# A change to a kernel

A Trainium2 kernel in Tile. Each change is traced through the code before it is run; then its result is given, and at the end why.

## The inputs

From the reference program:

~~~python
D_MODEL = 1024
BATCH = 1
SEQ = 256
DEPTH = 2
HEAD_DIM = 64
A_HEADS = 8
A_KV = 2
B_HEADS = 8
B_KV = 2
C_HEADS = 16
D_FF = 2816
GRID_W = 64
Q_BLOCK = 128
WINDOW = 128
NA_KH = 8
NA_KW = 16
ROPE_THETA = 10000.0
EPS = 1e-6
EVEN_IN = (A_HEADS + 2 * A_KV + B_HEADS + 2 * B_KV) * HEAD_DIM
EVEN_OUT = (A_HEADS + B_HEADS) * HEAD_DIM
ODD_IN = 3 * C_HEADS * HEAD_DIM
ODD_OUT = C_HEADS * HEAD_DIM
NEG_INF = -1e30
DEPTH_2 = 1
N_ATTN_HEADS = 8
ATTN_HEAD_DIM = 64
ATTN_WIDTH = N_ATTN_HEADS * ATTN_HEAD_DIM
N_REC_HEADS = 4
REC_HEAD_DIM = 128
REC_WIDTH = N_REC_HEADS * REC_HEAD_DIM
D_MIX = ATTN_WIDTH + REC_WIDTH
IN_COLS = 3 * ATTN_WIDTH + N_ATTN_HEADS + 4 * REC_WIDTH
CONV_WIDTH = 3
FOX_BLOCK = 128
HGRN_CHUNK = 64
LN_EPS = 1e-5
RMS_EPS = 1e-6
DEEPNORM_ALPHA = (2.0 * DEPTH_2) ** 0.25
DEEPNORM_BETA = (8.0 * DEPTH_2) ** -0.25
_drawn_inputs = setup_inputs
def setup_inputs(seed=0):
    out = dict(first_inputs(seed))
    for name, value in second_inputs(seed + 1).items():
        if name != "x":
            out[name + "_2"] = value
    return out
def setup_inputs(seed=0):
    import zlib
    import numpy as np
    out = dict(_drawn_inputs(seed))
    spreads = {}
    factors = {'a_q_norm': 6.509,
     'a_k_norm': 7.196,
     'b_sink': 8.0,
     'c_rel_bias': 3.087,
     'fox_f_bias_2': 4.666,
     'fox_norm_g_2': 3.433,
     'hgrn_norm_g_2': 6.089,
     'ln_mix_b_2': 2.846,
     'conv_b_2': 8.0,
     'ln_ffn_b_2': 2.737}
    for name, (base, spread) in spreads.items():
        noise = np.random.default_rng([zlib.crc32(name.encode()), seed]).standard_normal(out[name].shape)
        drawn = base * np.exp(spread * noise) if base else spread * noise
        out[name] = __import__('jax').numpy.asarray(drawn.astype(out[name].dtype))
    for name, factor in factors.items():
        out[name] = (out[name] * factor).astype(out[name].dtype)
    return out
~~~

## The kernel

This version passes the check below. Parts that the changes do not touch are left out, as marked.

~~~python
import math
from contextlib import ExitStack, nullcontext
import numpy as np
import concourse.bass as bass
import concourse.tile as tile
from concourse import mybir
from concourse.masks import make_identity
F32 = mybir.dt.float32
F32R = mybir.dt.float32r
AF = mybir.ActivationFunctionType
ALU = mybir.AluOpType
AX = mybir.AxisListType
P = 128
T = 256
D = 1024
DFF = 2816
KD = D // P
KF = DFF // P
BLK = 1024
NSLOT = 23
LOOK = 6
NWB = 5
NRAW = 5
NC1 = 14
NC2 = 7
NDEF = 6
MF = 0
FB = 0
EP = 1
R1 = 1
R2 = 1
P0 = 5
P1 = 16
PM = 2
S1 = 5
B1 = 8
S2 = 5
B2 = 8
COLS = ["ffn1_norm0", "mix_norm0", "ffn2_norm0", "ffn1_norm1", "mix_norm1", "ffn2_norm1",
        "final_norm", "ln_emb_g", "ln_emb_b", "fox_g", "hgrn_g", "ln_mix_g", "ln_mix_b",
        "conv0", "conv1", "conv2", "convb"]
COLW = [8] * 9 + [4, 4, 8, 8] + [44] * 4
COLO = {n: int(sum(COLW[:i])) for i, n in enumerate(COLS)}
NCOL = int(sum(COLW))
def _cols(w, starts, width=P):
    return [w[:, s:s + width] for s in starts]
def _wt(w, c0):
    return w[:, c0:c0 + P].reshape(KD, P, P).transpose(1, 0, 2).reshape(1, P, BLK)
def _ws(w):
    n = w.shape[1]
    assert n == 512
    k = w.shape[0] // P
    return w.reshape(k // 2, 2, P, n).transpose(0, 2, 1, 3).reshape(k // 2, P, BLK)
def _wd(w):
    k, m = w.shape[0] // P, w.shape[1] // P
    t = w.reshape(k, P, m, P).transpose(2, 0, 1, 3).reshape(m * k // 8, 8, P, P)
    return t.transpose(0, 2, 1, 3).reshape(m * k // 8, P, BLK)
def _wo(w):
    h = w.shape[0] // 2
    return np.concatenate([_wd(w[:h]), _wd(w[h:])])
def _ffn_blocks(wg, wu, wd):
    out = []
    for i in range(KF):
        out += [_wt(wg, i * P), _wt(wu, i * P)]
    out.append(_wd(wd))
    return np.concatenate(out)
def stage_blocks(stage, a):
    if stage in ("ffn10", "ffn20", "ffn11", "ffn21"):
        n, l = stage[:4], int(stage[4])
        return _ffn_blocks(a[f"{n}_w_gate"][l], a[f"{n}_w_up"][l], a[f"{n}_w_down"][l])
    if stage == "mix0":
        w, wo = a["even_w_in"][0], a["even_w_out"][0]
        hs = [w[:, i * 64:(i + 1) * 64] for i in range(24)]
        qa, ka, va, qb, kb, vb = hs[:8], hs[8:10], hs[10:12], hs[12:20], hs[20:22], hs[22:24]
        cat = lambda l: np.concatenate(l, axis=1)
        wor = wo.reshape(2, 8, 64, D)[:, HORD].reshape(D, D)
        return np.concatenate([_ws(cat(ka + va + kb + vb)), _ws(cat([qa[i] for i in HORD])),
                               _ws(cat([qb[i] for i in HORD])), _wo(wor)])
    if stage == "mix1":
        w = a["odd_w_qkv"][0]
        out = [_ws(w[:, 2 * D:2 * D + 512]), _ws(w[:, 2 * D + 512:])]
        for t in range(KD):
            out += [_wt(w, t * P), _wt(w, D + t * P)]
        return np.concatenate(out + [_wo(a["odd_w_out"][0])])
    if stage == "mix2":
        w = a["w_in_2"][0]
        qa, ka, va, qr = 0, 512, 1024, 1544
        fr, ir, gr = 2056, 2568, 3080
        out = [_wt(w, qr + t * P) for t in range(4)]
        out += [_wt(w, ka + t * P) for t in range(2)]
        out += [_ws(w[:, fr:fr + 512]), _ws(w[:, ir:ir + 512])]
        out += [_wt(w, ka + t * P) for t in range(2, 4)]
        out += [_wt(w, qa + t * P) for t in range(4)]
        out += [_ws(w[:, va:va + 512]), _ws(w[:, gr:gr + 512])]
        wo = a["w_o_2"][0]
        return np.concatenate(out + [_wo(wo)])
    if stage == "ffn2":
        w, wd = a["w_up_2"][0], a["w_down_2"][0]
        out = []
        for i in range(KF):
            out += [_wt(w, i * P), _wt(w, DFF + i * P)]
        t = np.concatenate([wd[:, c:c + 256].reshape(KF, P, 256) for c in (512, 768)])
        t = t.reshape(KF // 2, 4, P, 256).transpose(0, 2, 1, 3).reshape(KF // 2, P, BLK)
        return np.concatenate(out + [_ws(wd[:, :512]), t])
    raise KeyError(stage)
HORD = [0, 4, 1, 5, 2, 6, 3, 7]
STAGE_NBLK = {"ffn10": 66, "ffn20": 66, "ffn11": 66, "ffn21": 66, "mix0": 20, "mix1": 32, "mix2": 36, "ffn2": 66}
def _rope_tables():
    f = np.float32
    def cs(pos, dim):
        inv = (f(10000.0) ** (-np.arange(0, dim, 2, dtype=f) / f(dim))).astype(f)
        ang = (pos.astype(f)[:, None] * inv[None, :]).astype(f)
        return np.cos(ang).astype(f), np.sin(ang).astype(f)
    pos = np.arange(T)
    cr, sr = cs(pos // 64, 32)
    cc, sc = cs(pos % 64, 32)
    c1, s1 = cs(pos, 64)
    ca = np.concatenate([cr, cr, cc, cc], 1)
    sa = np.concatenate([-sr, sr, -sc, sc], 1)
    cb = np.concatenate([c1, c1], 1)
    sb = np.concatenate([-s1, s1], 1)
    t = np.stack([ca, sa, cb, sb], 1).reshape(2, P, 4 * 64)
    return np.ascontiguousarray(t.transpose(1, 0, 2)).reshape(P, 512)
def _band_mask():
    q, k = np.arange(T)[:, None], np.arange(T)[None, :]
    m = np.where(np.abs(q - k) <= 128, 0.0, -1e30).astype(np.float32)
    return np.ascontiguousarray(m.reshape(2, P, T).transpose(1, 0, 2)).reshape(P, 512)
def mix0_inputs(a):
    sw = np.concatenate([np.arange(16, 32), np.arange(16), np.arange(48, 64), np.arange(32, 48)])
    g = [a["a_q_norm"][0], a["a_q_norm"][0][sw], a["a_k_norm"][0], a["a_k_norm"][0][sw]]
    g = np.concatenate(g + [a["b_sink"][0][HORD]])
    return {"m0tab": np.concatenate([_rope_tables(), _band_mask()], 1),
            "m0row": np.ascontiguousarray(np.broadcast_to(g, (P, g.size)))}
def col_inputs(a):
    c = lambda v: v.reshape(-1, P).T
    return np.ascontiguousarray(np.concatenate([
        c(a["ffn1_norm"][0]), c(a["mix_norm"][0]), c(a["ffn2_norm"][0]),
        c(a["ffn1_norm"][1]), c(a["mix_norm"][1]), c(a["ffn2_norm"][1]),
        c(a["final_norm"]), c(a["ln_emb_g_2"]), c(a["ln_emb_b_2"]),
        c(a["fox_norm_g_2"][0]), c(a["hgrn_norm_g_2"][0]),
        c(a["ln_mix_g_2"][0]), c(a["ln_mix_b_2"][0]),
        c(a["conv_w_2"][0, 0]), c(a["conv_w_2"][0, 1]), c(a["conv_w_2"][0, 2]),
        c(a["conv_b_2"][0])], axis=1))
def mix1_inputs(a):
    c, w = np.arange(64)[:, None], np.arange(64)[None, :]
    cs = np.clip(c - 8, 0, 48)
    m = np.where((w >= cs) & (w < cs + 16), 0.0, -1e30).astype(np.float32)
    mask = np.tile(m, (2, 4))
    q, k = np.arange(T)[:, None], np.arange(T)[None, :]
    ri = k // 64 - q // 64 + 7
    ci = np.clip(k % 64 - q % 64 + 15, 0, 30)
    b = a["c_rel_bias"][0][:, ri, ci].reshape(KD, 2, 2, P, T)
    return {"m1mask": mask, "m1bias": np.ascontiguousarray(b.transpose(0, 3, 1, 2, 4)).reshape(KD, P, BLK)}
LEVELS = [64, 32, 16, 8, 4, 2, 1]
# ... lines 155 to 170 left out
def ffn2_inputs(a):
    return {"f2g": np.ascontiguousarray(a["ln_ffn_g_2"].reshape(1, D)),
            "f2b": np.ascontiguousarray(a["ln_ffn_b_2"].reshape(1, D))}
def host_arrays(a, stages):
    w = np.concatenate([stage_blocks(s, a) for s in stages])
    x = a["x"].reshape(T, KD, P).transpose(2, 1, 0)
    return {"wst": w, "xT": np.ascontiguousarray(x), "cols": col_inputs(a), **mix0_inputs(a), **mix1_inputs(a),
            **mix2_inputs(a), **ffn2_inputs(a)}
class K:
    def __init__(self, tc, ctx, aps, stages):
        self.tc, self.nc, self.aps, self.ctx = tc, tc.nc, aps, ctx
        pool = lambda n, b, **k: ctx.enter_context(tc.tile_pool(name=n, bufs=b, **k))
# ... lines 183 to 193 left out
    def slot(self, name, dt=F32, shape=(P, BLK)):
        t = self.sp.tile([P, BLK], dt, tag="slot", name=name, bufs=NSLOT)
        return t
    def tmp(self, tag, n, bufs=2, dt=F32):
        if n == T:
            return self.tp.tile([P, T], dt, tag="c1", name=tag, bufs=NC1)
        if n == 2 * T:
            return self.tp.tile([P, 2 * T], dt, tag="c2", name=tag, bufs=NC2)
        return self.tp.tile([P, n], dt, tag=tag, name=tag, bufs=bufs)
    def mm_ps(self):
        return self.pp.tile([P, 512], F32, tag="mm", name="mm", bufs=4)
    def six_ps(self):
        self.n6 = (self.n6 + 1) % 6
        return self.sc_ps() if self.n6 >= 4 else self.mm_ps()
    def sc_ps(self):
        return self.pp.tile([P, 512], F32, tag="sc", name="sc", bufs=2)
    def aux_ps(self):
        return self.pp.tile([P, 512], F32, tag="tr", name="aux", bufs=2)
    def load_unit(self, parts=1):
        if self.next_unit >= self.nblk:
            return
        u = self.next_unit
        self.next_unit += 1
        r = self.wp.tile([P, BLK], F32, tag="raw", name="raw", bufs=NRAW)
        n = BLK // parts
        for c in range(0, BLK, n):
            self.nc.sync.dma_start(out=r[:, c:c + n], in_=self.aps["wst"][u][:, c:c + n])
        self.raw[u] = r
    def load_late(self, out, src):
        with self.tc.issue_after(self.first_norm.ins):
            self.nc.gpsimd.dma_start(out=out, in_=src)
    def on_pool(self, b):
        n = b - (self.nblk - STAGE_NBLK["ffn2"])
        return P0 <= n < P1 and n % PM == 0
    def prep(self, parts=1):
# ... lines 229 to 233 left out
        wh = self.wp.tile([P, BLK], F32R, tag="wh", name="wh", bufs=NWB)
        wl = self.wp.tile([P, BLK], F32R, tag="wl", name="wl", bufs=NWB)
# ... lines 236 to 243 left out
    def block(self):
        b = self.cur
        self.cur += 1
        while self.next_prep < min(self.nblk, b + LOOK):
            self.prep()
        return self.ready.pop(b)
    def mm3(self, ps, wh, wl, xh, xl, first, last):
        mm = self.nc.tensor.matmul
        mm(ps, wh, xh, start=first, stop=False)
        mm(ps, wh, xl, start=False, stop=False)
        mm(ps, wl, xh, start=False, stop=last)
    def proj_t(self, ps):
        wh, wl = self.block()
        for k in range(KD):
            s = slice(k * P, (k + 1) * P)
            self.mm3(ps, wh[:, s], wl[:, s], self.xh(k), self.xl(k), k == 0, k == KD - 1)
    def proj_n(self, ps, after=None):
# ... lines 261 to 272 left out
    def mm3n(self, ps, xh, xl, wh, wl, first, last):
        mm = self.nc.tensor.matmul
        mm(ps, xh, wh, start=first, stop=False)
        mm(ps, xh, wl, start=False, stop=False)
        mm(ps, xl, wh, start=False, stop=last)
    def xh(self, k):
        return self.xht[k // 4][:, (k % 4) * T:(k % 4 + 1) * T]
    def xl(self, k):
        return self.xlt[k // 4][:, (k % 4) * T:(k % 4 + 1) * T]
    def x(self, k):
        return self.xt[:, k * T:(k + 1) * T]
    def col(self, n, j):
        o = COLO[n] + j
        return self.cols[:, o:o + 1]
    def setup(self):
        nc = self.nc
        self.xt = self.cp.tile([P, KD * T], F32, name="xt")
        self.cols = self.cp.tile([P, NCOL], F32, name="cols")
# ... lines 291 to 300 left out
        for _ in range(NRAW - 1):
            self.load_unit()
        self.ident = self.cp.tile([P, P], F32, name="ident")
        make_identity(nc, self.ident)
        nident = self.cp.tile([P, P], F32, name="nident")
        nc.vector.tensor_scalar(out=nident, in0=self.ident, scalar1=-1.0, scalar2=None, op0=ALU.mult)
        self.eye = {1.0: self.ident, -1.0: nident}
        self.ones = self.cp.tile([P, P], F32, name="ones")
        nc.vector.memset(self.ones, 1.0)
        self.eps = self.cp.tile([P, 3], F32, name="eps")
# ... lines 311 to 313 left out
    def norm_begin(self):
        self.xht = [self.slot(f"xh{i}", F32R) for i in range(2)]
        self.xlt = [self.slot(f"xl{i}", F32R) for i in range(2)]
# ... lines 317 to 330 left out
    def stat_cols(self, maps):
        ps = self.aux_ps()
        n = len(maps)
        for tt in range(2):
            for i, a in enumerate(maps):
                self.nc.tensor.matmul(ps[:, tt * n + i:tt * n + i + 1], a[:, tt * P:(tt + 1) * P],
                                      self.ones[:, 0:1], start=True, stop=True)
        return ps[:, :2 * n]
    def rsqrt(self, ss, scale, out, eps=0, ln=True):
        nc = self.nc
        n = out.shape[1]
        y, u, t = [self.tmp(f"nw{i}", 16, 3)[:, :n] for i in range(3)]
        nc.scalar.activation(u, ss, AF.Identity, scale=scale, bias=self.eps[:, eps:eps + 1])
        nc.scalar.activation(y, u, AF.Ln)
        self.last_exp = nc.scalar.activation(y, y, AF.Exp, scale=-0.5)
        nc.gpsimd.tensor_tensor(out=t, in0=y, in1=y, op=ALU.mult)
        nc.gpsimd.tensor_tensor(out=t, in0=t, in1=u, op=ALU.mult)
        nc.gpsimd.tensor_scalar(out=t, in0=t, scalar1=-0.5, scalar2=1.5, op0=ALU.mult, op1=ALU.add)
        nc.gpsimd.tensor_tensor(out=out, in0=t, in1=y, op=ALU.mult)
        return out
    def bcast_in(self, cols, sign=(1.0,)):
        dg = self.tmp("dg", len(cols) * T)
        for i, c in enumerate(cols):
            for tt in range(2):
                o = i * T + tt * P
                self.nc.scalar.activation(dg[:, o:o + P], self.eye[sign[i]], AF.Copy, scale=c[:, tt:tt + 1])
        return dg
    def bcast_out(self, dg, name):
        n = dg.shape[1]
        ps = self.aux_ps()
        self.nc.tensor.matmul(ps[:, :n], self.ones, dg, start=True, stop=True)
        out = self.tmp(name, n)
        self.nc.scalar.activation(out, ps[:, :n], AF.Copy)
        return out
    def bcast(self, cols, name):
        return self.bcast_out(self.bcast_in(cols), name)
    def norm_end(self, bcast=True):
        ss = self.stat_cols([self.acc])
        self.rcol = self.rsqrt(ss, 1.0 / D, self.tmp("rc", 2, 2))
        if bcast:
            self.rb = self.bcast([self.rcol], "rb")
    def ln_exp_tables(self):
        with self.tc.issue_after(self.last_act.ins):
            self.nc.scalar.preload_act_table_set("natural_log_exp_and_others")
    def ffn(self, next_gain):
# ... lines 376 to 398 left out
        for j in range(KD):
# ... lines 400 to 412 left out
            else:
                self.trans_tile(j)
    def head_scores(self, qT, kT, sc):
        ps = self.sc_ps().rearrange("p (a b) -> p a b", a=2)
        for qt in range(2):
            self.nc.tensor.matmul(ps[:, qt], qT[:, qt * P:(qt + 1) * P], kT, start=True, stop=True)
        return ps
    def head_exp(self, src, nm, den):
        nc = self.nc
        p = self.tmp("p", 2 * T).rearrange("p (a b) -> p a b", a=2)
        for qt in range(2):
            nc.scalar.activation(p[:, qt], src[:, qt], AF.Exp, bias=nm[:, qt:qt + 1],
                                 accum_out=den[:, qt:qt + 1])
        return p
    def head_norm(self, p, den):
        nc = self.nc
        rd = self.tmp("rd", 2, 3)
        nc.vector.reciprocal(rd, den)
        for qt in range(2):
            nc.vector.tensor_scalar(out=p[:, qt], in0=p[:, qt], scalar1=rd[:, qt:qt + 1],
                                    scalar2=None, op0=ALU.mult)
    def head_T(self, p):
        nc = self.nc
        ps = self.aux_ps().rearrange("p (a b) -> p a b", a=2)
        for qt in range(2):
            for kt in range(2):
                nc.tensor.transpose(ps[:, kt, qt * P:(qt + 1) * P], p[:, qt, kt * P:(kt + 1) * P], self.ident)
        pT = self.tmp("pT", 2 * T).rearrange("p (a b) -> p a b", a=2)
        nc.scalar.activation(pT, ps, AF.Copy)
        return pT
    def head_pv(self, po, pT, v, half):
        for kt in range(2):
            self.nc.tensor.matmul(po[half * 64:half * 64 + 64, :T], v[kt], pT[:, kt],
                                  start=kt == 0, stop=kt == 1)
    def split_tile(self, dh, dl, src):
        self.nc.scalar.activation(dh, src, AF.Copy)
        self.nc.vector.tensor_tensor(out=dl, in0=src, in1=dh.bitcast(F32), op=ALU.subtract)
# ... lines 450 to 471 left out
    def mix0(self, next_gain):
# ... lines 473 to 475 left out
        row = self.ap_.tile([P, 264], F32, tag="m0row", name="m0row", bufs=1)
# ... lines 477 to 486 left out
        CS = lambda n, tt: gq[:, n, tt]
        sink = row[:, 256:264]
        nsink = self.tmp("nsink", 8, 1)
        nc.vector.tensor_scalar(out=nsink, in0=sink, scalar1=-1.0, scalar2=None, op0=ALU.mult)
        def proj(dst, after=None):
            ps = [self.mm_ps() for _ in range(2)]
            for _ in self.proj_n(ps, after):
                pass
            for tt in range(2):
                nc.scalar.activation(dst[:, tt], ps[tt], AF.Copy, scale=self.rcol[:, tt:tt + 1])
        def rms(src, h, tagn):
            ss = self.tmp("ss" + tagn, 2 * h, 1)
            for tt in range(2):
                sq = self.tmp("w2", 512, 2)[:, :h * 64]
                nc.gpsimd.tensor_tensor(out=sq, in0=src[:, tt], in1=src[:, tt], op=ALU.mult)
                nc.vector.tensor_reduce(out=ss[:, tt * h:(tt + 1) * h],
                                        in_=sq.rearrange("p (h d) -> p h d", d=64), axis=AX.X, op=ALU.add)
            rr = self.rsqrt(ss, 1.0 / 64, self.tmp("rr" + tagn, 2 * h, 1))
            for tt in range(2):
                v = src[:, tt].rearrange("p (h d) -> p h d", d=64)
                nc.vector.tensor_tensor(out=v, in0=v, op=ALU.mult,
                                        in1=rr[:, tt * h:(tt + 1) * h].unsqueeze(2).to_broadcast([P, h, 64]))
        def rot(src, dst, h, n, sub):
            for tt in range(2):
                C, S = gq[:, n, tt, 0], gq[:, n, tt, 1]
# ... lines 512 to 519 left out
                SS = S.rearrange("p (g s d) -> p g s d", g=g, s=2).unsqueeze(1).to_broadcast([P, h, g, 2, sub // 2])
# ... lines 521 to 523 left out
                nc.vector.tensor_tensor(out=dst[:, tt], in0=dst[:, tt], in1=t, op=ALU.add)
        def tr(src, c0, dst, scale):
            ps = self.aux_ps().rearrange("p (a b) -> p a b", a=2)
            for tt in range(2):
                nc.tensor.transpose(ps[:, 0, tt * P:(tt + 1) * P], src[:, tt, c0:c0 + P], self.ident)
            nc.scalar.activation(dst, ps[:, 0], AF.Copy, scale=scale)
# ... lines 530 to 533 left out
        kT = self.slot("kT").rearrange("p (n c) -> p n c", n=4)
        qT = [self.slot(f"qT{i}").rearrange("p (n c) -> p n c", n=4) for i in range(2)]
        proj(kv, lambda: self.norm_end(False))
        ka, kb = kv[:, :, 0:128], kv[:, :, 256:384]
# ... lines 538 to 551 left out
        OH = lambda t: oh[t // 4][:, (t % 4) * T:(t % 4 + 1) * T]
        OL = lambda t: ol[t // 4][:, (t % 4) * T:(t % 4 + 1) * T]
        def soft_a(i, ps):
            nm, den = self.tmp("nm", 2, 3), self.tmp("den", 2, 3)
            nc.vector.tensor_reduce(out=nm, in_=ps, axis=AX.X, op=ALU.max, negate=True)
            p = self.head_exp(ps, nm, den)
            self.head_norm(p, den)
            return p
# ... lines 560 to 575 left out
        def head(b, t, half):
            r = slice(64 * half, 64 * half + 64)
            c = 128 + 256 * b + 64 * half
            return lambda: (qT[b][r, t], kT[r, b], [kv[:, kt, c:c + 64] for kt in range(2)], 4 * b + t, half)
        hs = [head(0, t, half) for t in range(4) for half in range(2)]
        for i, _ in enumerate(self.attention(hs, soft_a, OH, OL)):
# ... lines 582 to 587 left out
        for _ in self.out_half(OH, OL, 1, next_gain):
            pass
    def mix1(self, next_gain):
        nc = self.nc
        mask = self.ap_.tile([P, T], F32, tag="m1m", name="m1m", bufs=1)
        self.load_late(mask, self.aps["m1mask"])
        bias = {}
        def load_bias(t):
            b = self.slot("m1b")
            nc.gpsimd.dma_start(out=b, in_=self.aps["m1bias"][t])
            b3 = b.rearrange("p (n k) -> p n k", n=4)
            nc.gpsimd.tensor_tensor(out=b3, in0=b3, in1=mask.unsqueeze(1).to_broadcast([P, 4, T]), op=ALU.add)
            bias[t] = b3
# ... lines 601 to 612 left out
        OH = lambda t: oh[t // 4][:, (t % 4) * T:(t % 4 + 1) * T]
        OL = lambda t: ol[t // 4][:, (t % 4) * T:(t % 4 + 1) * T]
        qk = {}
        def qkproj():
            for t in range(KD):
                q, k = self.tmp("qT", T, 2), self.tmp("kT", T, 2)
                pq = self.mm_ps()[:, :T]
                yield from self.proj_t_steps(pq)
                nc.vector.scalar_tensor_tensor(out=q, in0=pq, scalar=0.125, in1=self.rb,
                                               op0=ALU.mult, op1=ALU.mult)
                pk = self.mm_ps()[:, :T]
                yield from self.proj_t_steps(pk)
                nc.vector.tensor_tensor(out=k, in0=pk, in1=self.rb, op=ALU.mult)
                qk[t] = (q, k)
# ... lines 627 to 642 left out
        def head(t, half):
            r = slice(64 * half, 64 * half + 64)
            c = (2 * t + half) % 8 * 64
            return lambda: (qk[t][0][r], qk[t][1][r], [v[t // 4][:, kt, c:c + 64] for kt in range(2)], t, half)
        main = qkproj()
        for _ in range(4):
# ... lines 649 to 651 left out
        self.interleave(main, att, stop_main=True)
        self.interleave(self.out_half(OH, OL, 0, None), att)
        self.norm_begin()
        for _ in self.out_half(OH, OL, 1, next_gain):
            pass
    def ln_begin(self):
        self.lacc = None
    def ln_tile(self, z, w):
        nc = self.nc
        if self.lacc is None:
            self.lacc = z, w
            return
        acc = self.tmp("lacc", 2 * T, 2)
        for i, v in enumerate((z, w)):
            nc.gpsimd.tensor_tensor(out=acc[:, i * T:i * T + T], in0=v, in1=self.lacc[i], op=ALU.add)
        self.lacc = acc[:, :T], acc[:, T:]
    def ln_end(self, eps, g, b, ndef, SPOS, BPOS):
# ... lines 669 to 671 left out
        with self.tc.manual_schedule(engines={mybir.EngineType.PE}):
# ... lines 673 to 682 left out
            A = self.rsqrt(q, 1.0, self.tmp("lA", 2, 2), eps)
# ... lines 684 to 700 left out
    def ln_apply(self, g, b, tiles):
        nc = self.nc
        for j in tiles:
            x = self.x(j)
            e = nc.gpsimd if j % 2 else nc.vector
            e.tensor_tensor(out=x, in0=self.mb, in1=x, op=ALU.subtract)
            e.tensor_tensor(out=x, in0=x, in1=self.nAb, op=ALU.mult)
            nc.scalar.activation(x, x, AF.Identity, scale=self.col(g, j), bias=self.col(b, j))
            nc.scalar.activation(self.xh(j), x, AF.Copy)
            nc.vector.tensor_tensor(out=self.xl(j), in0=x, in1=self.xh(j).bitcast(F32), op=ALU.subtract)
# ... lines 711 to 723 left out
    def def_tile(self, j, gain):
        nc = self.nc
        o = (j % 3) * 258
        h, l = self.dh[j // 3][:, o:o + T], self.dl[j // 3][:, o:o + T]
        nc.scalar.activation(h, self.x(j), AF.Copy, scale=gain)
        nc.vector.scalar_tensor_tensor(out=l, in0=self.x(j), scalar=gain, in1=h.bitcast(F32),
                                       op0=ALU.mult, op1=ALU.subtract)
    def def_proj(self, i):
        ps = self.six_ps()
        self.dps[i] = ps
        wh, wl = self.block()
        for k in range(KD):
            s = slice(k * P, (k + 1) * P)
            o = (k % 3) * 258
            self.mm3(ps[:, :258], wh[:, s], wl[:, s], self.dh[k // 3][:, o:o + 258],
                     self.dl[k // 3][:, o:o + 258], k == 0, k == KD - 1)
            if k % 2 == 1:
                yield i if k == KD - 1 else None
    def def_out(self, i):
        nc = self.nc
        ps = self.dps.pop(i)
        wb = self.tmp("wgb", 2, 4)
        nc.vector.tensor_copy(wb, ps[:, 256:258])
        v = self.tmp("dv", T)
        nc.vector.scalar_tensor_tensor(out=v, in0=self.mb, scalar=wb[:, 0:1], in1=ps[:, :T],
                                       op0=ALU.mult, op1=ALU.subtract)
        nc.gpsimd.tensor_tensor(out=v, in0=v, in1=self.nAb, op=ALU.mult)
        return v, wb[:, 1:2]
    def trans_tile(self, j):
        nc = self.nc
        if j == 0:
# ... lines 755 to 758 left out
            nc.vector.tensor_tensor(out=self.g2, in0=g, in1=g, op=ALU.mult)
            nc.vector.tensor_scalar(out=self.g2, in0=self.g2, scalar1=1e-5, scalar2=None, op0=ALU.add)
            nc.vector.tensor_tensor(out=self.gg, in0=g, op=ALU.mult,
                                    in1=self.cols[:, COLO["ln_emb_g"]:COLO["ln_emb_g"] + KD])
# ... lines 763 to 769 left out
    def trans(self):
        return self.ln_end(2, "ln_emb_g", "ln_emb_b", 6, S1, B1)
    def mix2(self, first):
        nc = self.nc
        ALPHA = 2.0 ** 0.25
        fa = self.ap_.tile([P, 64], F32, tag="m2fa", name="m2fa", bufs=1)
        self.load_late(fa, self.aps["m2fa"])
        fb = self.ap_.tile([P, 1], F32, tag="m2fb", name="m2fb", bufs=1)
        self.load_late(fb[:8], self.aps["m2fb"])
        tri = self.ap_.tile([P, P], F32, tag="m2tri", name="m2tri", bufs=1)
        self.load_late(tri, self.aps["m2tri"])
        msk = self.ap_.tile([P, BLK], mybir.dt.uint8, tag="m2msk", name="m2msk", bufs=1)
# ... lines 782 to 786 left out
        for tt in range(2):
            pf = self.slot("patf")
            nc.gpsimd.dma_start(out=pf, in_=self.aps["m2pat"][tt])
            pat.append((pf, self.slot("patr", F32R)))
        qrT = self.slot("qrT").rearrange("p (h t) -> p h t", h=4)
        for t in range(4):
            v, b = first[t]
            self.last_act = nc.scalar.activation(qrT[:, t], v, AF.Silu, bias=b)
        fq, fk = [self.slot(n).rearrange("p (h t) -> p h t", h=4) for n in ("fq", "fk")]
        for t in range(2):
            v, b = first[4 + t]
            nc.scalar.activation(fk[:, t], v, AF.Identity, bias=b)
        self.ln_exp_tables()
        with self.tc.issue_after(self.last_act.ins):
            for pf, pr in pat:
                nc.scalar.activation(pr, pf, AF.Copy)
        pat = [pr for _, pr in pat]
        ps = self.aux_ps()
        for k in range(KD):
            nc.tensor.matmul(ps[:8, :T], fa[:, k * 8:(k + 1) * 8], self.x(k), start=k == 0, stop=k == KD - 1)
        nf, na, ng = [self.tmp(n, T, 1)[:8] for n in ("s", "sg", "hp")]
        nc.vector.tensor_scalar(out=nf, in0=ps[:8, :T], scalar1=fb[:8], scalar2=-1.0, op0=ALU.add, op1=ALU.mult)
        nc.vector.scalar_tensor_tensor(out=na, in0=nf, scalar=-1.0, in1=nf, op0=ALU.mult, op1=ALU.min)
        nc.scalar.activation(na, na, AF.Exp)
        nc.scalar.activation(na, na, AF.Ln, bias=1.0)
        nc.vector.scalar_tensor_tensor(out=ng, in0=nf, scalar=0.0, in1=na, op0=ALU.max, op1=ALU.add)
        ncs = self.tmp("t", T, 2)[:8]
        on8 = self.tmp("on8", T, 1)[:8]
        nc.vector.memset(on8, 1.0)
        nc.vector.tensor_tensor_scan(out=ncs, data0=on8, data1=ng, initial=0.0, op0=ALU.mult, op1=ALU.add)
        scr = self.dp.tile([8, T], F32, name="scr")
        nc.gpsimd.dma_start(out=scr, in_=ncs)
        nat = lambda n, dt=F32: self.slot(n, dt).rearrange("p (t c) -> p t c", t=2)
        pf = [self.mm_ps() for _ in range(2)]
        for _ in self.proj_n(pf):
            pass
        f, lf, kr = nat("f"), nat("lf"), nat("kr")
        for tt in range(2):
# ... lines 825 to 835 left out
        for tt in range(2):
            self.split_tile(lh[:, tt], ll[:, tt], lf[:, tt])
        def projn(dst, fn=AF.Copy):
            ps = [self.mm_ps() for _ in range(2)]
            yield from self.proj_n(ps)
            for tt in range(2):
                nc.scalar.activation(dst[:, tt], ps[tt], fn)
        vr = nat("vr")
        for _ in projn(vr):
            pass
        kT = self.slot("kTr").rearrange("p (h t) -> p h t", h=4)
        for h in range(4):
            ps = self.aux_ps()
            for tt in range(2):
                nc.tensor.transpose(ps[:, tt * P:(tt + 1) * P], kr[:, tt, h * P:(h + 1) * P], self.ident)
            nc.scalar.activation(kT[:, h], ps[:, :T], AF.Copy)
        mixn = [self.slot(f"mix{tt}") for tt in range(2)]
        ssr = self.tmp("ssr", 8, 1)
        va = nat("va")
        sg = nat("sgr")
        def main():
            for dst, t, sc in [(fk, 2, 1.0), (fk, 3, 1.0)] + [(fq, t, 0.125) for t in range(4)]:
                ps = self.mm_ps()[:, :T]
                yield from self.proj_t_steps(ps)
                nc.scalar.activation(dst[:, t], ps, AF.Copy, scale=sc)
            yield from projn(va)
        def hgrn():
            for h in range(4):
                E = [self.slot(f"E{tt}").rearrange("p (l t) -> p l t", l=8) for tt in range(2)]
                for tt in range(2):
                    for hf in range(2):
                        ps = self.mm_ps()
                        c = slice(hf * 512, (hf + 1) * 512)
                        hs = slice(h * P, (h + 1) * P)
                        nc.tensor.matmul(ps, lh[:, tt, hs], pat[tt][:, c], start=True, stop=False)
                        nc.tensor.matmul(ps, ll[:, tt, hs], pat[tt][:, c], start=False, stop=True)
                        nc.scalar.activation(E[tt][:, hf * 4:hf * 4 + 4], ps.rearrange("p (l t) -> p l t", l=4), AF.Exp)
                    yield
                k3 = kT[:, h].rearrange("p (t c) -> p t c", t=2)
                q3 = qrT[:, h].rearrange("p (t c) -> p t c", t=2)
                nc.vector.tensor_tensor(out=E[0][:, 7], in0=E[0][:, 7], in1=k3[:, 0], op=ALU.mult)
                nc.vector.tensor_tensor(out=E[1][:, 7], in0=E[1][:, 7], in1=q3[:, 1], op=ALU.mult)
                for l, B in enumerate(LEVELS):
                    for o, src in ((0, k3), (1, q3)):
                        for tt in range(2):
                            v = E[tt][:, l].rearrange("p (n s b) -> p n s b", s=2, b=B)[:, :, o]
                            s = src[:, tt].rearrange("p (n s b) -> p n s b", s=2, b=B)[:, :, o]
                            e = nc.gpsimd if (l * 4 + o * 2 + tt) % 8 < EP else nc.vector
                            e.tensor_tensor(out=v, in0=v, in1=s, op=ALU.mult)
                yield
                A = self.ap_.tile([P, 3, P], F32, tag="A", name="A", bufs=2)
                nc.gpsimd.memset(A, 0.0)
                for l2 in range(4):
                    ps = self.sc_ps().rearrange("p (a b) -> p a b", a=2)
                    for li in range(2):
                        l = 2 * l2 + li
                        for tt in range(2):
                            a, b = (E[tt][:, l], E[tt][:, l]) if l < 7 else (k3[:, tt], q3[:, tt])
                            nc.tensor.matmul(ps[:, li, tt * P:(tt + 1) * P], a, b, start=True, stop=True)
                        nc.vector.copy_predicated(A[:, 0:2], msk[:, l].unsqueeze(1).to_broadcast([P, 2, P]),
                                                  ps[:, li].rearrange("p (t c) -> p t c", t=2))
                    yield
                ps = self.aux_ps()
                nc.tensor.matmul(ps[:, :P], E[0][:, 7], E[1][:, 7], start=True, stop=True)
                nc.scalar.activation(A[:, 2], ps[:, :P], AF.Copy)
                yield
                ps = self.aux_ps()
                hs = slice(h * P, (h + 1) * P)
                nc.tensor.matmul(ps[:, 0:P], A[:, 0], vr[:, 0, hs], start=True, stop=True)
                nc.tensor.matmul(ps[:, P:2 * P], A[:, 2], vr[:, 0, hs], start=True, stop=False)
                nc.tensor.matmul(ps[:, P:2 * P], A[:, 1], vr[:, 1, hs], start=False, stop=True)
                for tt in range(2):
                    o = mixn[tt][:, 512 + h * P:512 + (h + 1) * P]
                    nc.vector.tensor_copy(o, ps[:, tt * P:(tt + 1) * P])
                    jk = self.tmp("jk", P, 2)
                    nc.scalar.activation(jk, ps[:, tt * P:(tt + 1) * P], AF.Square,
                                         accum_out=ssr[:, tt * 4 + h:tt * 4 + h + 1])
                yield
        def mixT(dst, src, gain):
            ps = self.aux_ps()
            for tt in range(2):
                nc.tensor.transpose(ps[:, tt * P:(tt + 1) * P], mixn[tt][:, src * P:(src + 1) * P], self.ident)
            nc.scalar.activation(OH(dst), ps[:, :T], AF.Copy, scale=gain)
            nc.vector.scalar_tensor_tensor(out=OL(dst), in0=ps[:, :T], scalar=gain, in1=OH(dst).bitcast(F32),
                                           op0=ALU.mult, op1=ALU.subtract)
        def hgrn_end(rr):
            for h in range(4):
                for tt in range(2):
                    o = mixn[tt][:, 512 + h * P:512 + (h + 1) * P]
                    nc.vector.scalar_tensor_tensor(out=o, in0=o, scalar=rr[:, tt * 4 + h:tt * 4 + h + 1],
                                                   in1=sg[:, tt, h * P:(h + 1) * P], op0=ALU.mult, op1=ALU.mult)
            for t in range(4):
                mixT(4 + t, 4 + t, self.col("hgrn_g", t))
        kd = self.slot("kd").rearrange("p (h k) -> p h k", h=8)
        kb = [self.slot(f"kb{g}").rearrange("p (h k) -> p h k", h=4) for g in range(2)]
        def fox_bias():
            for g in range(2):
                h = slice(4 * g, 4 * g + 4)
                nc.gpsimd.dma_start(out=kb[g], in_=scr[h, :].partition_broadcast(P))
                t = tri.unsqueeze(1).to_broadcast([P, 4, P])
                nc.gpsimd.tensor_tensor(out=kd[:, h], in0=kb[g][:, :, :P], in1=t, op=ALU.add)
                nc.gpsimd.tensor_tensor(out=kb[g][:, :, P:], in0=kb[g][:, :, P:], in1=t, op=ALU.add)
        den = self.tmp("fden", 16, 1)
        def fox():
            n = 8
            st = {}
            for i in range(n + 3):
                if i < n:
                    r = slice(64 * (i % 2), 64 * (i % 2) + 64)
                    q, k = fq[r, i // 2], fk[r, i // 2]
                    ps = self.sc_ps().rearrange("p (a b) -> p a b", a=2)
                    nc.tensor.matmul(ps[:, 0, :P], q[:, :P], k[:, :P], start=True, stop=True)
                    nc.tensor.matmul(ps[:, 1], q[:, P:], k, start=True, stop=True)
                    nm = self.tmp("nm", 2, 3)
                    mx = self.tmp("mx", 2, 3)
                    for qt, b in enumerate((kd[:, i], kb[i // 4][:, i % 4])):
                        w = b.shape[1]
                        nc.vector.tensor_tensor_reduce(out=ps[:, qt, :w], in0=ps[:, qt, :w], in1=b,
                                                       scale=1.0, scalar=-3e38, op0=ALU.add, op1=ALU.max,
                                                       accum_out=mx[:, qt:qt + 1])
                    nc.vector.tensor_scalar(out=nm, in0=mx, scalar1=-1.0, scalar2=None, op0=ALU.mult)
                    p = self.tmp("p", 2 * T).rearrange("p (a b) -> p a b", a=2)
                    for qt, w in enumerate((P, T)):
# ... lines 959 to 961 left out
                    st[i] = [p, None]
                yield
                j = i - 2
                if 0 <= j < n:
# ... lines 966 to 973 left out
                if 0 <= j < n:
                    p, pT = st.pop(j)
                    if j % 4 == 0:
                        po = self.mm_ps().rearrange("p (t h d) -> p t h d", t=2, h=4)
                    c = slice(j * 64, (j + 1) * 64)
                    nc.tensor.matmul(po[:, 0, j % 4], pT[:, :P], va[:, 0, c], start=True, stop=True)
                    nc.tensor.matmul(po[:, 1, j % 4], pT[:, P:2 * P], va[:, 0, c], start=True, stop=False)
                    nc.tensor.matmul(po[:, 1, j % 4], pT[:, 2 * P:], va[:, 1, c], start=False, stop=True)
                    if j % 4 == 3:
                        g = j // 4
# ... lines 984 to 987 left out
                        for tt in range(2):
# ... lines 989 to 993 left out
                            nc.gpsimd.tensor_tensor(out=sq, in0=o, in1=o, op=ALU.mult)
                            nc.vector.tensor_reduce(out=ss[:, tt * 4:tt * 4 + 4], axis=AX.X, op=ALU.add,
                                                    in_=sq.rearrange("p (h d) -> p h d", h=4))
                        rr = self.rsqrt(ss, 1.0 / 64, self.tmp("frr", 8, 2))
                        for tt in range(2):
                            o3 = mixn[tt][:, g * 256:g * 256 + 256].rearrange("p (h d) -> p h d", h=4)
                            nc.vector.tensor_tensor(out=o3, in0=o3, op=ALU.mult,
                                                    in1=rr[:, tt * 4:tt * 4 + 4].unsqueeze(2).to_broadcast([P, 4, 64]))
                        for t in range(2):
                            mixT(2 * g + t, 2 * g + t, self.col("fox_g", 2 * g + t))
                yield
        oh = [self.slot(f"oh{i}", F32R) for i in range(2)]
        ol = [self.slot(f"ol{i}", F32R) for i in range(2)]
        OH = lambda t: oh[t // 4][:, (t % 4) * T:(t % 4 + 1) * T]
        OL = lambda t: ol[t // 4][:, (t % 4) * T:(t % 4 + 1) * T]
        side = hgrn()
        PEs = lambda f: self.tc.manual_schedule(engines={mybir.EngineType.PE}) if f else nullcontext()
        with PEs(MF & 1):
            if FB == 0:
                fox_bias()
            self.interleave(main(), side, stop_main=True, ratio=R1)
        if FB == 1:
            fox_bias()
        with PEs(MF & 2):
            self.interleave(fox(), side, ratio=R2)
        for _ in projn(sg):
            pass
        rr = self.rsqrt(ssr, 1.0 / P, self.tmp("rrr", 8, 1))
        with self.tc.issue_after(self.last_exp.ins):
            for tt in range(2):
                self.last_act = nc.scalar.activation(sg[:, tt], sg[:, tt], AF.Silu)
        self.ln_exp_tables()
        hgrn_end(rr)
        for _ in self.out_half(OH, OL, 0, None, ALPHA, six=True):
            pass
        self.ln_begin()
        self.def_begin("ln_mix_g", "ln_mix_b")
        for _ in self.out_half(OH, OL, 1, None, None, True):
            pass
        return self.ln_end(1, "ln_mix_g", "ln_mix_b", NDEF, S2, B2)
    def ffn2(self, first):
        nc = self.nc
        hh = [self.slot(f"hh{i}", F32R) for i in range(6)]
        hl = [self.slot(f"hl{i}", F32R) for i in range(6)]
        h = lambda t, k: t[k // 4][:, (k % 4) * T:(k % 4 + 1) * T]
        x2 = [self.slot(f"x2n{i}") for i in range(2)]
        for i in range(KF):
            y = []
            for u in range(2):
                c = u * KF + i
                t = self.tmp("s" if u == 0 else "sg", T)
                if 2 * i + u < len(first):
                    ps, b = first[2 * i + u]
                    nc.scalar.activation(ps, ps, AF.Identity, bias=b)
                else:
                    ps = self.six_ps()[:, :T]
                    self.proj_t(ps)
                nc.scalar.activation(t, ps, AF.Identity, scale=self.col("conv2", c), bias=self.col("convb", c))
                nc.vector.scalar_tensor_tensor(out=t[:, 1:], in0=ps[:, :T - 1], scalar=self.col("conv1", c),
                                               in1=t[:, 1:], op0=ALU.mult, op1=ALU.add)
                nc.vector.scalar_tensor_tensor(out=t[:, 2:], in0=ps[:, :T - 2], scalar=self.col("conv0", c),
                                               in1=t[:, 2:], op0=ALU.mult, op1=ALU.add)
                y.append(t)
            self.last_act = nc.scalar.activation(y[0], y[0], AF.Gelu)
            hp = self.tmp("hp", T)
# ... lines 1059 to 1074 left out
        for gi, (c0, cw) in enumerate(((0, 512), (512, 256), (768, 256))):
            ps = [self.mm_ps()[:, :cw] for _ in range(2)]
            held = []
            for k in range(KF):
# ... lines 1079 to 1082 left out
                w = wh[:, o:o + cw], wl[:, o:o + cw]
                late = gi == 2 and k >= KF - 16
                if late:
                    held.append((k, w))
                for tt in range(1 if late else 2):
                    self.down(ps[tt], h, hh, hl, k, tt, w)
            for tt in range(2):
# ... lines 1090 to 1092 left out
                x = x2[tt][:, c0:c0 + cw]
                nc.vector.tensor_tensor(out=x, in0=ps[tt], in1=x, op=ALU.add)
                nc.vector.bn_stats(out=st[:, tt, gi], in_=x)
                if gi == 2:
                    self.ffn2_out(tt, x2[tt], st[:, tt], gb)
    def ffn2_out(self, tt, x2, st, gb):
# ... lines 1099 to 1107 left out
        for i, c in enumerate(cs):
            x = x2[:, c]
            if i == 2:
                nc.scalar.activation(x, x, AF.Copy, scale=rr)
                nc.gpsimd.tensor_tensor(out=x, in0=x, in1=gb[1][:, c], op=ALU.add)
            else:
                nc.vector.scalar_tensor_tensor(out=x, in0=x, scalar=rr, in1=gb[1][:, c],
                                               op0=ALU.mult, op1=ALU.add)
            if i % 2:
                c = slice(c.stop - 512, c.stop)
                nc.sync.dma_start(out=self.aps["out"][0, tt * P:(tt + 1) * P, c], in_=x2[:, c])
    def down(self, ps, h, hh, hl, k, tt, w):
        s = slice(tt * P, (tt + 1) * P)
        self.mm3n(ps, h(hh, k)[:, s], h(hl, k)[:, s], *w, k == 0, k == KF - 1)
    def proj_t_steps(self, ps):
        wh, wl = self.block()
        for k in range(KD):
            s = slice(k * P, (k + 1) * P)
            self.mm3(ps, wh[:, s], wl[:, s], self.xh(k), self.xl(k), k == 0, k == KD - 1)
            if k % 4 == 3:
                yield
    def out_half(self, oh, ol, half, gain, alpha=None, ln=False, six=False):
        nc = self.nc
        n = 0
        for j in range(KD):
            ps = (self.six_ps() if six else self.mm_ps())[:, :T]
            for k in range(4):
                if n % 8 == 0:
# ... lines 1136 to 1139 left out
                if k % 2 == 1:
                    yield
            x = self.x(j)
            if alpha is not None:
# ... lines 1144 to 1148 left out
            if ln:
# ... lines 1150 to 1152 left out
                self.def_tile(j, self.col("ln_mix_g", j))
    def interleave(self, main, side, stop_main=False, ratio=1):
        live = [main] + [side] * ratio
        while live:
            for g in list(live):
                if g not in live:
                    continue
                try:
                    next(g)
                except StopIteration:
                    live = [o for o in live if o is not g]
                    if g is main and stop_main:
                        return
# ... lines 1166 to 1180 left out
STAGES = ["ffn10", "mix0", "ffn20", "ffn11", "mix1", "ffn21", "mix2", "ffn2"]
def kernel(**inputs):
# ... lines 1183 to 1188 left out
    for n, v in arrays.items():
        aps[n] = nc.dram_tensor(n, v.shape, mybir.dt.from_np(v.dtype), kind="ExternalInput").ap()
    aps["out"] = nc.dram_tensor("out", (1, T, D), F32, kind="ExternalOutput").ap()
# ... lines 1192 to 1197 left out
~~~

## The check

Each version is built for the chip and then run in the instruction-level simulator with its race detector on. The run must end, and the outputs must be finite and agree with the reference within bounds. A version can fail by a data race, a semaphore race, a deadlock, NaN or inf, wrong values, a read of memory that it has not written, or a refusal by the build. The simulator fills memory that was never written with NaN and refuses most reads of bytes that still belong to an earlier tile. Tile gives a tile its slot at its first write; tiles of one tag take their slots in the order in which the code first writes them, while other ready work may be reordered; a deadlock over slots is found when the kernel is built. The race detector takes semaphore waits and drains, with what follows from them, as order. Queue order serves between TensorE's matmuls and transposes, except in the row-tile case below; on another engine it does not order a compute instruction's write after an earlier compute instruction's read, whatever the distance. It also counts as data races, when nothing orders them, two engines on one PSUM bank and 32-partition quadrant, reads included; two matmuls from different row tiles of one tiling mode into one bank and quadrant; and two Pool instructions in which different Q7 cores both read or both write the same 16 partitions, the cores being counted from each operand's start partition. A wait on an engine's compute instruction covers its earlier compute instructions. Most reads of SBUF or PSUM bytes last written under another tensor's name are refused, padding included.

## Change 1, to the kernel above

~~~diff
--- before.py
+++ after.py
@@ -24,11 +24,16 @@
 NC1 = 14
 NC2 = 7
 NDEF = 6
-MF = 0
-FB = 0
+ORD = ["q0", "va", "q1", "k2", "q2", "k3", "q3", "sg"]
+HSC = 0
+FSC = 0
+WM = 10
+WA = 10
+WB = 10
+WF = 10
+SB = 0
+SF = 4
 EP = 1
-R1 = 1
-R2 = 1
 P0 = 5
 P1 = 16
 PM = 2
@@ -89,9 +94,12 @@
         out = [_wt(w, qr + t * P) for t in range(4)]
         out += [_wt(w, ka + t * P) for t in range(2)]
         out += [_ws(w[:, fr:fr + 512]), _ws(w[:, ir:ir + 512])]
-        out += [_wt(w, ka + t * P) for t in range(2, 4)]
-        out += [_wt(w, qa + t * P) for t in range(4)]
-        out += [_ws(w[:, va:va + 512]), _ws(w[:, gr:gr + 512])]
+        for d in ORD:
+            if len(d) == 2 and d[1].isdigit():
+                out.append(_wt(w, (qa if d[0] == "q" else ka) + int(d[1]) * P))
+            else:
+                c = {"va": va, "sg": gr}[d]
+                out.append(_ws(w[:, c:c + 512]))
         wo = a["w_o_2"][0]
         return np.concatenate(out + [_wo(wo)])
     if stage == "ffn2":
@@ -854,14 +862,25 @@
         va = nat("va")
         sg = nat("sgr")
         def main():
-            for dst, t, sc in [(fk, 2, 1.0), (fk, 3, 1.0)] + [(fq, t, 0.125) for t in range(4)]:
+            for d in ORD:
+                if d == "va":
+                    yield from projn(va)
+                    continue
+                if d == "sg":
+                    yield from projn(sg)
+                    continue
+                dst, t, sc = (fq if d[0] == "q" else fk), int(d[1]), (0.125 if d[0] == "q" else 1.0)
                 ps = self.mm_ps()[:, :T]
                 yield from self.proj_t_steps(ps)
                 nc.scalar.activation(dst[:, t], ps, AF.Copy, scale=sc)
-            yield from projn(va)
-        def hgrn():
+        hsc = [self.sc_ps, self.mm_ps, self.six_ps][HSC]
+        fsc = [self.sc_ps, self.mm_ps, self.six_ps][FSC]
+        hE, done = {}, []
+        def hgrn_a():
             for h in range(4):
-                E = [self.slot(f"E{tt}").rearrange("p (l t) -> p l t", l=8) for tt in range(2)]
+                while h > len(done) + 1:
+                    yield
+                hE[h] = E = [self.slot(f"E{tt}").rearrange("p (l t) -> p l t", l=8) for tt in range(2)]
                 for tt in range(2):
                     for hf in range(2):
                         ps = self.mm_ps()
@@ -883,10 +902,17 @@
                             e = nc.gpsimd if (l * 4 + o * 2 + tt) % 8 < EP else nc.vector
                             e.tensor_tensor(out=v, in0=v, in1=s, op=ALU.mult)
                 yield
+        def hgrn_b():
+            for h in range(4):
+                while h not in hE:
+                    yield
+                E = hE.pop(h)
+                k3 = kT[:, h].rearrange("p (t c) -> p t c", t=2)
+                q3 = qrT[:, h].rearrange("p (t c) -> p t c", t=2)
                 A = self.ap_.tile([P, 3, P], F32, tag="A", name="A", bufs=2)
                 nc.gpsimd.memset(A, 0.0)
                 for l2 in range(4):
-                    ps = self.sc_ps().rearrange("p (a b) -> p a b", a=2)
+                    ps = hsc().rearrange("p (a b) -> p a b", a=2)
                     for li in range(2):
                         l = 2 * l2 + li
                         for tt in range(2):
@@ -910,6 +936,7 @@
                     jk = self.tmp("jk", P, 2)
                     nc.scalar.activation(jk, ps[:, tt * P:(tt + 1) * P], AF.Square,
                                          accum_out=ssr[:, tt * 4 + h:tt * 4 + h + 1])
+                done.append(h)
                 yield
         def mixT(dst, src, gain):
             ps = self.aux_ps()
@@ -943,7 +970,7 @@
                 if i < n:
                     r = slice(64 * (i % 2), 64 * (i % 2) + 64)
                     q, k = fq[r, i // 2], fk[r, i // 2]
-                    ps = self.sc_ps().rearrange("p (a b) -> p a b", a=2)
+                    ps = fsc().rearrange("p (a b) -> p a b", a=2)
                     nc.tensor.matmul(ps[:, 0, :P], q[:, :P], k[:, :P], start=True, stop=True)
                     nc.tensor.matmul(ps[:, 1], q[:, P:], k, start=True, stop=True)
                     nm = self.tmp("nm", 2, 3)
@@ -1006,18 +1033,23 @@
         ol = [self.slot(f"ol{i}", F32R) for i in range(2)]
         OH = lambda t: oh[t // 4][:, (t % 4) * T:(t % 4 + 1) * T]
         OL = lambda t: ol[t // 4][:, (t % 4) * T:(t % 4 + 1) * T]
-        side = hgrn()
-        PEs = lambda f: self.tc.manual_schedule(engines={mybir.EngineType.PE}) if f else nullcontext()
-        with PEs(MF & 1):
-            if FB == 0:
-                fox_bias()
-            self.interleave(main(), side, stop_main=True, ratio=R1)
-        if FB == 1:
-            fox_bias()
-        with PEs(MF & 2):
-            self.interleave(fox(), side, ratio=R2)
-        for _ in projn(sg):
-            pass
+        fox_bias()
+        gens = [[main(), WM, 0], [hgrn_a(), WA, 0], [hgrn_b(), WB, SB], [fox(), WF, SF]]
+        tick = 0
+        while gens:
+            for g in list(gens):
+                if tick < g[2]:
+                    continue
+                g.append(0) if len(g) == 3 else None
+                g[3] += g[1]
+                while g[3] >= 10:
+                    g[3] -= 10
+                    try:
+                        next(g[0])
+                    except StopIteration:
+                        gens.remove(g)
+                        break
+            tick += 1
         rr = self.rsqrt(ssr, 1.0 / P, self.tmp("rrr", 8, 1))
         with self.tc.issue_after(self.last_exp.ins):
             for tt in range(2):
~~~

### Trace

**Step 1. The hunks, in order.**
- Constants: MF, FB, R1, R2 go. ORD, HSC=0, FSC=0, WM=WA=WB=WF=10, SB=0 and SF=4 come in.
- `stage_blocks`: the mix2 blocks after `fr` and `ir` are laid out in ORD, with `gr` under "sg".
- `main()`: walks ORD and now also projects `sg`.
- `hsc`, `fsc`, `hE`, `done`: new selectors and hand-over state.
- `hgrn` is split. `hgrn_a` makes the E tiles (tag "slot"), the Exp writes and the level multiplies. `hgrn_b` makes A, the score matmuls into "sc" PSUM, the `A` @ `vr` products, `mixn` and `ssr`, and appends to `done`.
- `fox`: `fsc()` replaces `self.sc_ps()`.
- Driver: `fox_bias()` once, then a round-robin over main, hgrn_a, hgrn_b and fox with weights and start ticks. The separate `projn(sg)` goes.

**Step 2. Does the weight stream still match its consumer?** ORD is q0, va, q1, k2, q2, k3, q3, sg. The host emits one `_wt` block for each q or k and one `_ws` group (1024/128/2 = 4 blocks) for va and sg. The total is 4+2+4+4 + 6·1 + 2·4 + 8 = 36, which equals `"mix2": 36`. `main()` consumes the same list in the same order, and no other generator in the round-robin calls `self.block()` on printed lines. The scale of 0.125 for q and 1.0 for k is kept. The lines `for d in ORD:` on both sides close this.

**Step 3. Selectors.** `[self.sc_ps, self.mm_ps, self.six_ps][0]` is `self.sc_ps` for both, so the tag stays "sc" with two bufs, [128, 512] fp32, one 2 KiB bank. Nothing changes in shape or bank.

**Step 4. The driver arithmetic.** Each entry is [generator, weight, start]. On its first eligible tick a zero is appended, then `g[3] += g[1]` makes it 10, and the inner `while` runs `next` once and returns to 0. So every live generator advances once per tick, in the order main, hgrn_a, hgrn_b, fox. Starts are 0, 0, 0 and 4. The driver itself terminates when all four are exhausted.

**Step 5. Tick 0 by hand.**
main: `proj_t_steps` for q0 runs k = 0..3 and yields.

hgrn_a: h=0, `len(done)`=0, the condition `0 > 1` is false. Then `hE[h] = E = [self.slot(f"E{tt}")...]`. The key is entered in `hE` at the `tile()` calls, before any write. For tt=0 the two hf trips write E[0] levels 0..7 by Exp, and the `yield` inside the tt loop returns. At this point E[1] has no write and E[0] has had none of the multiplies by `k3` or `q3`.

hgrn_b: SB=0, so it also runs at tick 0. Its guard is `while h not in hE: yield`. Key 0 is present, so it does not yield. `E = hE.pop(h)`, then A is zeroed, `hsc()` gives an "sc" tile, and l2=0 starts.

**Step 6. Is the guard enough to keep hgrn_b behind the producer?** For l2=0, li=0, l=0: tt=0 issues matmul(ps[:, 0, 0:128], E[0][:, 0], E[0][:, 0]), and tt=1 issues matmul(ps[:, 0, 128:256], E[1][:, 0], E[1][:, 0]). The tt=1 operands are [128, 128] slices of a tile whose first write is `nc.scalar.activation(E[tt][:, hf * 4:hf * 4 + 4], ..., AF.Exp)` with tt=1. That call is made by hgrn_a's second `next`, at tick 1. Tile takes dependences from the order in which the code issues accesses, so there is no read-after-write edge from a write not yet issued. The later write can only be ordered after this read. Nothing else writes E[1] under that name earlier. The read therefore meets memory that has no data of this tile: never written, or left by whichever earlier "slot" tile held the bytes. The guard tests that the list exists, not that it is filled, so the suspicion stands.

**Step 7. Does anything later move the read back?** `done` only holds hgrn_a back (`while h > len(done) + 1`), and holds nothing in hgrn_b. There is no semaphore, `issue_after` or manual dependency between the halves on printed lines. The scheduler may reorder ready work but keeps the traced dependences, which here run read first.

**Step 8. The same head would also be numerically wrong.** At tick 0 hgrn_b reads E[0] levels 0 and 1 as bare exponentials. The multiplies come at hgrn_a's third `next`, tick 2, while hgrn_b has by then passed l2=1 (tick 1) and, later in tick 2, takes l2=2 after the multiplies. So levels 0 to 3 use unmultiplied factors for head 0. This is a second consequence, met after the unwritten read.

**Step 9. A middle and the last head.** hgrn_a takes h=1 at ticks 3 to 5. hgrn_b spends six yields on head 0 (four l2, one for `A[:, 2]`, one after `done.append`), so it pops head 1 at tick 6, after the head is full. hgrn_a opens head 2 at tick 6 and hgrn_b pops it at tick 12; heads 2 and 3 are full before use. Only head 0 is exposed.

**Step 10. fox against main.** q0 is copied into `fq[:, 0]` at tick 2, before fox's first read at tick 4, and `fk[:, 0:2]` comes from `first`. For heads 2 onward the order against q1, k2, q2, k3 and q3 depends on the yields of `proj_n` and of fox lines 966 to 973, which are left out. No finding is taken from that.

**Step 11. Slots.** Two heads of E now take four of the 23 slots. With xh/xl 4, qrT/fq/fk 3, pat 2, lh/ll 2, vr, kT, mixn 2, va, and kd/kb 3, the sum is 19 + 4 = 23. `sg` is first written after the last matmuls that read xh/xl, so those four can be released. `oh[0]` and `ol[0]` can take the slots of pat and lh/ll, whose last readers stand in earlier code. No cycle shows on the printed lines.

**Step 12. Weighing.** The tick-0 read of E[1] holds on every schedule and precedes the wrong values of head 0; the fox order rests on hidden yields. The forecast is a refused read of a tile that has not been written, from `hE[h] = E` being published before its Exp writes. A build that objects to a tile without a slot, or a slot deadlock there, is the lesser possibility.

Verdict before the run: it reads memory that it has not written, or goes out of bounds (chance of passing: 3 in 100).

### Result

The version read memory that it had not written, or went out of bounds.

~~~text
RuntimeError: Attempt to read data for sbuf tensor E1_12706 (id: 1874) accessed memory that's potentially conflicting with
  - dh2_11427 (line 203, 
~~~

## Trying a fix

Step 6 found it: `E1_12706` is `E[1]` of head 0, read at tick 0 on bytes last held by `dh2_11427`; the message is cut there. `hE[h]` must follow the multiplies, which also cures step 8. `fox` trusts ticks likewise for `fq`, `fk`, `va`; it needs guards.

~~~diff
--- before.py
+++ after.py
@@ -866,4 +866,5 @@
                 if d == "va":
                     yield from projn(va)
+                    have.add("va")
                     continue
                 if d == "sg":
@@ -874,12 +875,13 @@
                 yield from self.proj_t_steps(ps)
                 nc.scalar.activation(dst[:, t], ps, AF.Copy, scale=sc)
+                have.add(d)
         hsc = [self.sc_ps, self.mm_ps, self.six_ps][HSC]
         fsc = [self.sc_ps, self.mm_ps, self.six_ps][FSC]
-        hE, done = {}, []
+        hE, done, have = {}, [], {"k0", "k1"}
         def hgrn_a():
             for h in range(4):
                 while h > len(done) + 1:
                     yield
-                hE[h] = E = [self.slot(f"E{tt}").rearrange("p (l t) -> p l t", l=8) for tt in range(2)]
+                E = [self.slot(f"E{tt}").rearrange("p (l t) -> p l t", l=8) for tt in range(2)]
                 for tt in range(2):
                     for hf in range(2):
@@ -902,4 +904,5 @@
                             e = nc.gpsimd if (l * 4 + o * 2 + tt) % 8 < EP else nc.vector
                             e.tensor_tensor(out=v, in0=v, in1=s, op=ALU.mult)
+                hE[h] = E
                 yield
         def hgrn_b():
@@ -969,4 +972,6 @@
             for i in range(n + 3):
                 if i < n:
+                    while not {f"q{i // 2}", f"k{i // 2}"} <= have:
+                        yield
                     r = slice(64 * (i % 2), 64 * (i % 2) + 64)
                     q, k = fq[r, i // 2], fk[r, i // 2]
@@ -1000,4 +1005,6 @@
                 j = i - 3
                 if 0 <= j < n:
+                    while "va" not in have:
+                        yield
                     p, pT = st.pop(j)
                     if j % 4 == 0:
~~~

Head 0 is now published at tick 2, after its Exp writes and multiplies, so every read of E follows its writes. The guards cannot stall for good, because `main` waits for no other generator. Two heads of E still bring the count to 23 of 23 slots; head 3's last E read comes at tick 24, and `fox` may first write `oh[0]` before that. A slot held on a left-out line is the main risk. Chance of passing: 83 in 100.

The patched version passed the check.

The run confirms the repair as a whole; the patched version was not run on a chip. Publishing `hE[h]` after the multiplies cures the fault and gives up the start of `hgrn_b` on head 0 at ticks 0 and 1. `SB = 2` (not run) would also put head 0's reads after its writes, but only by the count of ticks. "it needs guards" is not proven: no run tested them alone, and whether they ever wait, like the tick at which `oh[0]` is written, rests on left-out lines.

## Why change 1 failed

Tile takes dependences in the order in which the code issues accesses, and the check refuses most reads of bytes that still belong to an earlier tile, this one among them. Before the change a single `hgrn` generator issued writes, multiplies and reads of E in that order. The fault would also show on a chip: the matmul would take stale bytes as an operand and head 0 would be wrong (not run).

The trace in hindsight. Steps 5 and 6 decided it, and they hold. Recounted: 36 blocks in mix2, three yields per head in `hgrn_a`, six in `hgrn_b`; in the failing version head 1 is popped at tick 6 and head 2 at tick 12, in the patched version at ticks 8 and 14. Step 10 (`fox` against `main`) rested on left-out lines of `proj_n` and `fox`. The failing run stops too early to settle it, and the patched version carries guards there, so its pass does not settle it either. Step 11's slot count used printed names only, but its conclusion holds: a deadlock over slots is found when the kernel is built, the failing version got past the build to a refused read in the simulator, and the patched version passed.

To carry over. When a generator is split into producer and consumer under a round-robin driver, check that every write the consumer depends on is issued before its read. A key that the consumer waits for ensures this only if it is stored after those writes, or with no `yield` between it and the last of them; here it was stored when the tile list is made, with yields before the later writes. Run the first ticks by hand.
